# A change to a kernel

A Trainium2 kernel in Tile. Each change is traced through the code before it is run; then its result is given, and at the end why.

## The inputs

From the reference program:

~~~python
D_MODEL = 1024
BATCH = 1
SEQ = 1024
DEPTH = 2
CTX_LEN = 256
GRID_W = 64
N_MIXERS = 3
MIXER_POOL = 0
MIXER_ATTN = 1
MIXER_RET = 2
POOL_WINDOWS = (2, 4, 8, 16)
POOL_GROUP = D_MODEL // 4
ATTN_HEADS = 8
ATTN_KV_HEADS = 2
ATTN_HEAD_DIM = D_MODEL // ATTN_HEADS
ATTN_GROUP = ATTN_HEADS // ATTN_KV_HEADS
Q_BLOCK = 128
ROPE_THETA = 10000.0
RET_HEADS = 4
RET_DK = D_MODEL // RET_HEADS
RET_DV = 2 * D_MODEL // RET_HEADS
RET_CHUNK = 128
D_FF = 2816
CONV_WIDTH = 3
EPS = 1e-6
kernel_name = 'hybrid_pool_gqa_retention_convffn_dit'
_drawn_inputs = setup_inputs
def setup_inputs(seed: int = 0) -> dict:
    key = jax.random.key(seed)
    ks = jax.random.split(key, 22)
    n_pool, n_attn, n_ret = _layer_counts()
    d = D_MODEL
    def nrm(k, shape):
        return jax.random.normal(k, shape, jnp.float32)
    def w(k, shape, fan_in, gain=1.0):
        return nrm(k, shape) * (gain * fan_in ** -0.5)
    def ones_noise(k, shape):
        return 1.0 + 0.05 * nrm(k, shape)
    decay_base = jnp.asarray(np.log(2.0 ** (5 + np.arange(RET_HEADS)) - 1.0).astype(np.float32))
    return {
        'x': nrm(ks[0], (BATCH, SEQ, d)),
        'c': nrm(ks[1], (BATCH, d)),
        'ctx': nrm(ks[2], (BATCH, CTX_LEN, d)),
        'c_ctx': nrm(ks[3], (d,)),
        'ada_w': w(ks[4], (DEPTH, d, 6 * d), d, 0.5),
        'ada_b': 0.01 * nrm(ks[5], (DEPTH, 6 * d)),
        'norm_w': ones_noise(ks[6], (DEPTH, 2, d)),
        'pool_w': w(ks[7], (n_pool, 4, POOL_GROUP, POOL_GROUP), POOL_GROUP),
        'pool_b': 0.01 * nrm(ks[8], (n_pool, d)),
        'pool_scale': ones_noise(ks[9], (n_pool, d)),
        'attn_w_qkv': w(ks[10], (n_attn, d, (ATTN_HEADS + 2 * ATTN_KV_HEADS) * ATTN_HEAD_DIM), d),
        'attn_q_gain': ones_noise(ks[11], (n_attn, ATTN_HEAD_DIM)),
        'attn_k_gain': ones_noise(ks[12], (n_attn, ATTN_HEAD_DIM)),
        'attn_w_o': w(ks[13], (n_attn, ATTN_HEADS * ATTN_HEAD_DIM, d), ATTN_HEADS * ATTN_HEAD_DIM),
        'ret_w_in': w(ks[14], (n_ret, d, 2 * RET_HEADS * RET_DK + 2 * RET_HEADS * RET_DV), d),
        'ret_decay_logit': decay_base[None, None, :] + 0.1 * nrm(ks[15], (n_ret, 2, RET_HEADS)),
        'ret_gn_w': ones_noise(ks[16], (n_ret, RET_HEADS * RET_DV)),
        'ret_w_out': w(ks[17], (n_ret, RET_HEADS * RET_DV, d), RET_HEADS * RET_DV),
        'ffn_w_up': w(ks[18], (DEPTH, d, 2 * D_FF), d),
        'ffn_conv_w': w(ks[19], (DEPTH, CONV_WIDTH, 2 * D_FF), CONV_WIDTH),
        'ffn_conv_b': 0.01 * nrm(ks[20], (DEPTH, 2 * D_FF)),
        'ffn_w_down': w(ks[21], (DEPTH, D_FF, d), D_FF),
    }
def setup_inputs(seed=0):
    import zlib
    import numpy as np
    out = dict(_drawn_inputs(seed))
    spreads = {}
    factors = {'ctx': 8.0,
     'c_ctx': 3.441,
     'ada_b': 3.839,
     'pool_b': 8.0,
     'pool_scale': 3.914,
     'attn_q_gain': 8.0,
     'attn_k_gain': 8.0,
     'ffn_conv_b': 8.0}
    for name, (base, spread) in spreads.items():
        noise = np.random.default_rng([zlib.crc32(name.encode()), seed]).standard_normal(out[name].shape)
        drawn = base * np.exp(spread * noise) if base else spread * noise
        out[name] = __import__('jax').numpy.asarray(drawn.astype(out[name].dtype))
    for name, factor in factors.items():
        out[name] = (out[name] * factor).astype(out[name].dtype)
    return out
~~~

## The kernel

This version passes the check below. Parts that the changes do not touch are left out, as marked.

~~~python
from contextlib import ExitStack
import numpy as np
import concourse.bass as bass
import concourse.tile as tile
from concourse import mybir
from concourse.masks import make_identity
from concourse._compat import with_exitstack
F32 = mybir.dt.float32
F32R = mybir.dt.float32r
AF = mybir.ActivationFunctionType
ALU = mybir.AluOpType
AX = mybir.AxisListType
PSUM = bass.MemoryType.PSUM
DRAM = bass.MemoryType.DRAM
P = 128
# ... lines 16 to 28 left out
GRID_W = 64
# ... lines 30 to 39 left out
def _rope_table():
# ... lines 41 to 43 left out
    row = (pos // GRID_W).astype(np.float32)[:, None] * inv
    col = (pos % GRID_W).astype(np.float32)[:, None] * inv
    t = np.concatenate([np.cos(row), np.cos(col), np.sin(row), np.sin(col)], axis=1)
    return np.ascontiguousarray(t.astype(np.float32))
def _band_table():
# ... lines 49 to 51 left out
    for g, w in enumerate(WINDOWS):
# ... lines 53 to 64 left out
def backbone(ctx: ExitStack, tc: tile.TileContext, io, out: bass.AP):
# ... lines 66 to 76 left out
    cp = ctx.enter_context(tc.tile_pool(name="const", bufs=1))
# ... lines 78 to 84 left out
    mod = cp.tile([P, 2, 6, 2, KT], F32, name="mod")
# ... lines 86 to 93 left out
    def at(kb, *shape, r=False):
        n, o = int(np.prod(shape)), int(round(kb * 1024))
        key = o, n, r
        if key not in placed:
            placed[key] = nc.alloc_sbuf_tensor_at(
                f"a{o}_{n}{'r' if r else ''}", [P, n], F32R if r else F32, offset=arena0 + o).ap()
        v = placed[key]
        if len(shape) == 2:
            v = v.rearrange("p (a b) -> p a b", b=shape[1])
        elif len(shape) == 3:
            v = v.rearrange("p (a b c) -> p a b c", b=shape[1], c=shape[2])
        return v
# ... lines 106 to 144 left out
    def on(t, *fns):
        for fn in fns:
            todo.append((t, len(todo), fn))
# ... lines 148 to 188 left out
    def queue(key, kb, fn):
        loads.append((tenant.get(kb), fn))
# ... lines 191 to 195 left out
    def queue_ada(n, kb):
        def fn():
# ... lines 198 to 200 left out
        queue(n, kb, fn)
# ... lines 202 to 224 left out
    def to_row(src, n, r, ps, stg):
        nc.tensor.transpose(ps[0 : n * KT, 0:P], src, ident)
        nc.vector.tensor_copy(stg[0 : n * KT], ps[0 : n * KT, 0:P])
        nc.sync.dma_start(row_d[r : r + n].rearrange("s (k p) -> (s k) p", p=P), stg[0 : n * KT])
# ... lines 229 to 237 left out
    def turned_rows(row, pt):
        for b in range(2):
            nc.tensor.transpose(pt[:, b * P : (b + 1) * P], row[:, b * P : (b + 1) * P], ident)
        return pt[:, 0:256].rearrange("p (b j r) -> p b j r", b=2, j=4)
    def ada_row(row=None):
        row = arow0() if row is None else row
        nc.vector.tensor_copy(row, bank(7)[:, 0:256])
        arows.append(row)
    arows = []
    def ada_turn(u, pt):
        ptv = turned_rows(arows.pop(), pt)
        bias = adab[0][:, u * 8 : u * 8 + 8].rearrange("p (j b) -> p b j", b=2)
        for s in range(2):
            nc.vector.tensor_tensor(
                out=mod[:, 0, u, s].rearrange("p (j b) -> p b j", b=2), in0=ptv[:, :, :, s], in1=bias, op=ALU.add)
    def scale_cols(l, sub, streams):
        for s in range(streams):
            m = mod[:, l, 3 * sub + 1, s]
# ... lines 256 to 266 left out
    def make_bands():
        o = 0
        for v in (1, 2):
            eng = nc.vector if v == 1 else nc.gpsimd
            eng.tensor_copy(bands[v], bands[0])
            for g, w in enumerate(WINDOWS):
# ... lines 273 to 281 left out
    def window(kt, o, n):
# ... lines 283 to 288 left out
        for i in tiles:
            first = i * P - w // 2 + 1
            a, b = max(first, o), min(i * P + P + w // 2, o + n)
            if a < b:
                parts.append((i, a, b, BOFF[g] - first))
        ps = one()
        for q, (i, a, b, sh) in enumerate(parts):
# ... lines 296 to 299 left out
    def fold_scale(s, kt):
        g, b = divmod(kt, 2)
        hi, lo, a = pwl[s][0][:, g, b], pwl[s][1][:, g, b], mod[:, 0, 1, s, kt : kt + 1]
# ... lines 303 to 306 left out
    def mix_cols():
        for s in range(2):
            nc.vector.tensor_tensor(out=mixa[:, s], in0=mod[:, 0, 2, s], in1=poolscale, op=ALU.mult)
# ... lines 310 to 331 left out
    def shift_a():
        nc.gpsimd.memset(zs, 0.0)
        for s in range(2):
            sh = mod[:, 0, 0, s]
            for g, w in enumerate(WINDOWS):
# ... lines 337 to 366 left out
    tenant.update({kb: "windows" for kb in (112, 116)})
# ... lines 368 to 391 left out
    for q, u in enumerate(units0[:5]):
# ... lines 393 to 409 left out
    for n, i in enumerate((0, 1, 8, 9, 2, 3, 4, 5, 6, 7)):
# ... lines 411 to 414 left out
    for n, i in enumerate((8, 9, 0, 1, 2, 3, 4, 5, 6, 7)):
# ... lines 416 to 432 left out
    def play(pe, acts):
        acts = sorted(acts, key=lambda a: a[0])
        t = n = 0
        for dur, fn in pe:
# ... lines 437 to 439 left out
            fn()
            t += dur
        for _, fn in acts[n:]:
            fn()
# ... lines 444 to 460 left out
    place = {(j, op): slots[4 * j + n] for j in range(2) for n, op in enumerate(PLAIN)}
    place.update({(j, op): slots[(8 * (j - 1) + n) % 12] for j in range(2, NJ) for n, op in enumerate(OPS)})
# ... lines 463 to 525 left out
    def timed(t, gaps, fns):
        return [(t + g, fn) for g, fn in zip(gaps, fns)]
# ... lines 528 to 556 left out
    def queue_up(j):
        for p in range(2):
            def fn(p=p):
# ... lines 560 to 562 left out
            queue((j, p), raw_kb[2 * (j % 2) + p], fn)
# ... lines 564 to 576 left out
    for _, _, fn in sorted(todo, key=lambda e: e[:2]):
        fn()
    def turn_h2(o, kt, pt):
# ... lines 580 to 584 left out
        sc, sh = mod[:, 0, 4, s, kt : kt + 1], mod[:, 0, 3, s, kt : kt + 1]
# ... lines 586 to 611 left out
    ada5_rows = [(0.2, lambda: ada_turn(5, bank(7)[:, 256:512])), (0.1, lambda: to_row(mod[:, 0, 5], 2, 0, bank(7), at(145, P)))]
    pe, end, use = turns[:3], {}, {}
    rest = turns[3:]
    def put(items, j=None, p=None, every=0, also=()):
        also = list(also)
        t0 = span(pe)
        for n, item in enumerate(items):
            pe.append(item)
            if every and rest and n % every == every - 1:
                pe.append(rest.pop(0))
            if also:
                pe.append(also.pop(0))
# ... lines 624 to 656 left out
    acts += [(t_lat + 2 + n, lambda m=m: t0_hi(m)) for n, m in enumerate((1, 0, 2, 3))]
    acts += [(t_lat + 6 + n, lambda m=m: t0_lo(m)) for n, m in enumerate((1, 0, 2, 3))]
    for j, t in ((0, end0), (1, end1)):
        acts += ctx_acts(j, end[j, "Gb"], end[j, "Vb"]) + lat_acts(j, t - 0.7 + 1.3 * j, t - 0.7, t + 4 + 1.2 * j)
    acts += [(t_raw + 0.1 * n, lambda op=op: w0_make(1, op)) for n, op in enumerate(PLAIN)]
    t_made = 0
    for j in range(2, NJ):
        if j < last:
            acts.append((max(t_made, use[j, "a11"][0] - 9) + 0.01, lambda j=j: w0_load(j + 1)))
        for n, op in enumerate(OPS):
# ... lines 667 to 669 left out
            acts.append((t, lambda j=j, op=op: w0_make(j, op)))
# ... lines 671 to 676 left out
    wd0 = Ring((at(a, D, r=True), at(b, D, r=True)) for a, b in ((80, 84), (88, 92), (124, 112), (116, 132)))
    g0_raw = Ring(at(o, 512) for o in (108, 110, 144, 146))
    g0_sp = Ring(hl(o, 512) for o in (120, 137, 64, 68))
    x0_in = Ring(at(o, D) for o in (76, 128))
    g2rows = [at(72, D), at(56, D)]
    dw_raw, dg_raw, d0 = {}, {}, {}
    def d0_wload(n):
        if n < len(seq0):
            dw_raw[n] = raw()
            nc.sync.dma_start(dw_raw[n], io["ffn_w_down"][0, seq0[n][1] * P : (seq0[n][1] + 1) * P])
    def d0_gload(n):
        if n < len(seq0):
            g, f = seq0[n]
            tiles = GROUPS0[g]
            dg_raw[n] = g0_raw()[:, 0 : len(tiles) * P]
            a = 0
            while a < len(tiles):
                m = 1
                while a + m < len(tiles) and tiles[a + m] == tiles[a] + m:
                    m += 1
                nc.sync.dma_start(dg_raw[n][:, a * P : (a + m) * P], g0_d[f][:, tiles[a] * P : (tiles[a] + m) * P])
                a += m
    def d0_split(n):
        if n < len(seq0):
            w, u = dw_raw.pop(n), dg_raw.pop(n)
            ws, gs = wd0(), tuple(x[:, 0 : u.shape[1]] for x in g0_sp())
            split(*gs, u, nc.vector)
            split(*ws, w)
            d0[n] = ws, gs
    def d0_next(n):
        d0_split(n)
        d0_wload(n + 4)
        d0_gload(n + 4)
    def d0_items(n, a):
        g, f = seq0[n]
        i = GROUPS0[g][a]
        def mm(half):
            (wh, wl), (gh, gl) = d0[n]
            c = half * 512
            mm3(bank(BANKS0[i][half]), gh[:, a * P : (a + 1) * P], gl[:, a * P : (a + 1) * P], wh[:, c : c + 512],
                wl[:, c : c + 512], f == 0, f == last)
        return [(T3, lambda half=half: mm(half)) for half in range(2)]
    xin0 = {}
    def x0_get(i):
        xin0[i] = x0_in()
        nc.sync.dma_start(xin0[i], x1_d[i * P : (i + 1) * P])
    def d0_out(i, half):
        c = half * 512
        v = tm(i, c, c + 512)
        nc.vector.tensor_tensor(out=v, in0=bank(BANKS0[i][half]), in1=g2rows[int(i >= NLT)][:, c : c + 512], op=ALU.mult)
        nc.vector.tensor_tensor(out=v, in0=v, in1=xin0[i][:, c : c + 512], op=ALU.add)
    rows = {2: 2, 5: 3}
    accs = [at(32 + 4 * s, D) for s in range(4)] + [at(92, D)]
    arow = [[at(o + 4 * q, D) for q in range(2)] for o in (48, 84)]
    ada_list = [(u, k) for u in range(6) for k in range(KT)]
    ADA0 = 3 * KT
    small = Ring((None,))
    def acc_of(u, s):
        return accs[2 * u + s if u < 2 else 0 if u == 2 else 4]
    def ada_row1(n):
        return arow[n >= ADA0][n % 2]
    def ada_load(n):
        u, k = ada_list[n]
        nc.sync.dma_start(ada_row1(n), ada_w[1, k * P : (k + 1) * P, u * D : (u + 1) * D])
    def ada_op(n):
        u, k = ada_list[n]
        streams = 2 if u < 2 else 1
        def op(s):
            acc, cc, wt = acc_of(u, s), c_t[:, k, s : s + 1], ada_row1(n)
            if n < ADA0 and k == 0:
                nc.vector.tensor_scalar(out=acc, in0=wt, scalar1=cc, scalar2=None, op0=ALU.mult)
            elif n < ADA0:
                nc.vector.scalar_tensor_tensor(out=acc, in0=wt, scalar=cc, in1=acc, op0=ALU.mult, op1=ALU.add)
            else:
                nc.gpsimd.tensor_scalar(out=wt if k else acc, in0=wt, scalar1=cc, scalar2=1.0, op0=ALU.mult, op1=ALU.mult)
            if n >= ADA0 and k:
                return
            if s == streams - 1 and n + 2 not in (ADA0, ADA0 + 1, len(ada_list), len(ada_list) + 1):
                ada_load(n + 2)
        return [lambda s=s: op(s) for s in range(streams)]
# ... lines 757 to 763 stand in the diff
            for s, acc in enumerate(av):
                for j in range(4):
                    nc.tensor.matmul(
                        ps[32 * j : 32 * j + 32], ones[:, s], acc[:, j * 256 : (j + 1) * 256],
                        start=s == 0, stop=s == streams - 1, tile_position=(0, 32 * j))
            nc.vector.tensor_copy(row, ps)
        def turn():
            ptv = turned_rows(row, small())
            for s in range(streams):
                nc.vector.tensor_tensor(out=mod[:, 1, u, s].rearrange("p (j b) -> p b j", b=2), in0=ptv[:, :, :, s],
                                        in1=bias, op=ALU.add)
            if u in (1, 4):
# ... lines 776 to 782 stand in the diff
    wq = {2: hl(0, KT, 512), 0: hl(32, KT, 512), 1: (at(80, KT, 512, r=True), at(64, KT, 512, r=True))}
    h1s = [hl(148, KT, P), hl(96, KT, P)]
    xh_, xf_ = at(104, D), at(108, D)
    kth, ktl = hl(112, KVH, TOK)
    NH = HEADS + KVH
    qks = [at(132 + 5 * q, NH, HD) for q in (2, 0)]
    qtmp, qtmp7 = at(137, NH, HD), at(40, NH, HD)
    vlat, vc = at(TM + 32, NLT, KVH * HD), at(156, NT - NLT, KVH * HD)
    css = [at(158 + 0.5 * q, 2, 64) for q in range(2)]
    wraws = {}
    wq_raw = Ring(at(o, D) for o in (96, 100, 148, 152))
    def wq_load(cg, q):
        wt = (wq_raw if cg == 2 else raw)().rearrange("p (k f) -> p k f", k=2)
        nc.sync.dma_start(wt, w_qkv[:, 2 * q : 2 * q + 2, cg * 512 : (cg + 1) * 512])
        wraws[cg, q] = wt
    def wq_split(cg, q, eng=None):
        hi, lo = (w[:, 2 * q : 2 * q + 2] for w in wq[cg])
        split(hi, lo, wraws.pop((cg, q)), eng)
    def stream(i):
        return int(i >= NLT)
    def norm_a(i, xh):
        nc.scalar.activation(xh, tm(i), AF.Square, accum_out=st[:, 0, i : i + 1])
        rstd_a(st[:, 0, i : i + 1], D, st[:, 2, i : i + 1])
    def norm_b(i, xh):
        rstd_b(st[:, 0, i : i + 1], D, *(st[:, q, i : i + 1] for q in range(1, 4)))
        nc.scalar.activation(xh, tm(i), AF.Copy, scale=st[:, 2, i : i + 1])
    def turn_half(i, l, sub, hf, xh, f, pt, on_act=False):
        s = stream(i)
        for q in range(4):
            nc.tensor.transpose(pt[:, q * P : (q + 1) * P], xh[:, (4 * hf + q) * P : (4 * hf + q + 1) * P], ident)
        for q in range(4):
            kt = 4 * hf + q
            o, sc, sh = (f[:, kt * P : (kt + 1) * P], mod[:, l, 3 * sub + 1, s, kt : kt + 1],
                         mod[:, l, 3 * sub, s, kt : kt + 1])
            if on_act:
                nc.scalar.activation(o, pt[:, q * P : (q + 1) * P], AF.Identity, scale=sc, bias=sh)
            else:
                nc.vector.tensor_scalar(out=o, in0=pt[:, q * P : (q + 1) * P], scalar1=sc, scalar2=sh,
                                        op0=ALU.mult, op1=ALU.add)
    def turn_tile(i, l, sub, xh, f, hi, lo, banks, on_act=False):
        for hf in range(2):
            turn_half(i, l, sub, hf, xh, f, banks(), on_act)
        split(hi, lo, f.rearrange("p (k t) -> p k t", k=KT))
    def prep_a(i):
        if i < NLT:
            nc.sync.dma_start(x2_d[i * P : (i + 1) * P], tm(i))
        norm_a(i, xh_)
    def rope_in(i):
        nc.sync.dma_start(css[i % 2].rearrange("p a b -> p (a b)"), io["rope"][i * P : (i + 1) * P])
    def prep_s(i):
        norm_b(i, xh_)
    def prep_b(i, hf, pt, on_act=False):
        turn_half(i, 1, 0, hf, xh_, xf_, pt, on_act)
        if hf:
            split(*h1s[i % 2], xf_.rearrange("p (k t) -> p k t", k=KT), None if i else nc.vector)
    def prep_items(i, banks, on_act=False):
        return [(0.45, lambda hf=hf: prep_b(i, hf, banks(), on_act)) for hf in range(2)]
    mmb = Ring(bank(b) for b in (4, 0, 1, 2, 3))
    def project(i, cg, bank_=None):
        hh, hlo = h1s[i % 2]
        wh, wl = wq[cg]
        qk = qks[i % 2]
        ps = []
        def mm(k):
            if not k:
                ps.append(mmb() if bank_ is None else bank_)
            mm3(ps[0], hh[:, k], hlo[:, k], wh[:, k], wl[:, k], k == 0, k == KT - 1)
        def evac():
            if cg < 2:
                nc.scalar.copy(qk[:, 4 * cg : 4 * cg + 4].rearrange("p h d -> p (h d)"), ps[0])
            else:
                nc.scalar.copy(qk[:, HEADS:NH].rearrange("p h d -> p (h d)"), ps[0][:, 0:256])
                nc.scalar.copy(vlat[:, i] if i < NLT else vc[:, i - NLT], ps[0][:, 256:512])
        return [(T3, lambda k=k: mm(k)) for k in range(KT)] + [(0, evac)]
    def shape_qk(i, which, part):
        lat = i < NLT
        h0, h1 = (0, HEADS) if which == "q" else (HEADS, NH)
        nh = h1 - h0
        qk = qks[i % 2]
        qv, tmp = qk[:, h0:h1], (qtmp7 if i == NLT - 1 and which == "q" else qtmp)[:, h0:h1]
# ... lines 863 to 911 left out
    def shape_acts(i, which, *times):
        return [(t, lambda p=p: shape_qk(i, which, p)) for p, t in enumerate(times[: 3 if i < NLT else 2])]
# ... lines 914 to 924 left out
    acts += [(base + 60 + n, lambda i=i: x0_get(i)) for n, i in enumerate(outs0[:2])]
    ada_ops = {u: [op for n, e in enumerate(ada_list) if e[0] == u for op in ada_op(n)] for u in range(6)}
# ... lines 927 to 933 left out
    for g, tiles in enumerate(GROUPS0):
# ... lines 935 to 937 left out
        for f in range(end_f):
            n = n0 + f
            acts.append((span(pe) + 2.7 * (n == 1), lambda n=n: d0_next(n + 2)))
            if g == 2 and f == end_f - 1:
                acts.append((span(pe) + 0.01, lambda n=n: d0_next(n + 3)))
# ... lines 943 to 947 left out
        if g == 2:
            tail = span(pe)
            acts.append((tail, lambda: d0_next(n0 + NJ - 1)))
# ... lines 951 to 953 left out
        else:
            for f in range(end_f, NJ):
                acts.append((span(pe) + 1.4 * (f - end_f), lambda n=n0 + f: d0_next(n + 2)))
        for a, i in enumerate(tiles):
# ... lines 958 to 963 left out
    small.n = 0
    acts += [(ta + 8 + 4.5 * n, op) for n, op in enumerate(op for u in range(3) for op in ada_ops[u])]
    acts += [(tb + 3, lambda: setattr(small, "items", [bank(4), bank(5)]))]
    acts += [(tc_ + 3, lambda: setattr(small, "items", [bank(2), bank(3)]))]
    for u, t in enumerate((tb + 12, tb + 60, tc_ + 10)):
        acts += [(t + 9 * n, fn) for n, fn in enumerate(ada_reduce(u))]
# ... lines 970 to 1017 left out
        for o, n in parts:
            mm3(psum[:, par * TOK + o : par * TOK + o + n], qh[:, h], ql[:, h],
                kth[:, kv, o : o + n], ktl[:, kv, o : o + n], True, True)
    def soft_max(u, h):
        par = h % 2
        pb, s_ = probs[(4 * u + h) % len(probs)], stt[:, 4 * (u % 2) + h]
        nc.vector.tensor_scalar(out=pb, in0=psum[:, par * TOK : (par + 1) * TOK], scalar1=-1.0, scalar2=None,
                                op0=ALU.mult, op1=ALU.min, accum_out=s_[:, 0:1])
    def soft_exp(u, h):
        pb, s_ = probs[(4 * u + h) % len(probs)], stt[:, 4 * (u % 2) + h]
        nc.scalar.activation(pb, pb, AF.Exp, scale=-1.0, bias=s_[:, 0:1], accum_out=s_[:, 1:2])
    def soft_div(u, h):
        pb, s_ = probs[(4 * u + h) % len(probs)], stt[:, 4 * (u % 2) + h]
        nc.vector.reciprocal(s_[:, 2:3], s_[:, 1:2])
        nc.gpsimd.tensor_scalar(out=pb, in0=pb, scalar1=s_[:, 2:3], scalar2=1.0, op0=ALU.mult, op1=ALU.mult)
    turned = {}
    def turn_p(n):
        u, k = divmod(n, NT)
        pt = ptb()
        for h in range(NHG):
            nc.tensor.transpose(pt[:, h * P : (h + 1) * P], probs[(4 * u + h) % len(probs)][:, k * P : (k + 1) * P], ident)
        turned[n] = pts()
        split(*turned[n], pt, nc.vector)
    def pv(n):
        u, k = divmod(n, NT)
        i, kv = divmod(u, KVH)
        ph, pl = turned.pop(n)
        mm3(bank(7), vh[:, k, kv * HD : (kv + 1) * HD], vl[:, k, kv * HD : (kv + 1) * HD], ph, pl, k == 0, k == NT - 1)
        if k == NT - 1:
            nc.scalar.copy(tm(i, kv * 512, (kv + 1) * 512), bank(7))
    wos = {}
    def wo_load(k):
        wos[k] = woraw()
        nc.sync.dma_start(wos[k], io["attn_w_o"][0, k * P : (k + 1) * P])
    def wo_split(k):
        split(woh[:, k], wol[:, k], wos.pop(k))
    def v_split(a, b, src):
        split(vh[:, a:b], vl[:, a:b], src, nc.vector)
    LOOK = 3
    TS, TT = 2.5 * T3, 0.44
    i7 = NLT - 1
    p70, p71 = project(i7, 0), project(i7, 1, bank(7))
    pe += project(i7, 2) + [(0.9, lambda: turn_q(i7 - 2, ptb))] + p70 + p71[:7] + [(0.2, lambda: turn_k(i7, ptb()))] + p71[7:]
    ahead = [(0, h) for h in range(NHG)] + [(1, 0), (1, 1)]
    for n, e in enumerate(ahead):
        t = span(pe) + TS
        pe += [(TS, lambda e=e: score(*e))]
        acts += [(t - 0.1, lambda e=e: soft_max(*e))]
        if n < 5:
            acts += [(t, lambda e=e: soft_exp(*e)), (t + 2.4, lambda e=e: soft_div(*e))]
    acts += shape_acts(i7, "k", base + 5.3, base + 6.5, base + 7)
    acts += [(base + 6, lambda: q_split(0)), (base + 11.5, lambda: q_split(1)), (base + 7.5, lambda: v_split(0, NLT, vlat)),
             (base + 14.1, lambda: v_split(NLT, NT, vc)), (base + 16.7, lambda: shape_qk(i7, "q", 0))]
    pe += [(TT, lambda n=n: turn_p(n)) for n in range(LOOK)]
    play(pe, acts)
    osp = [hl(96, KT, P), hl(140, KT, P)]
    grow, g2r, xr = at(104, D), at(128, D), at(148, D)
    def out_split(i):
        split(*osp[i % 2], tm(i).rearrange("p (h t) -> p h t", h=KT))
    def xr_load(i):
        nc.sync.dma_start(xr, x2_d[i * P : (i + 1) * P])
    def out_begin():
        row_in(grow, 2)
        out_split(0)
        xr_load(0)
        nc.scalar.activation(st[:, 3, 0:1], eps, AF.Sqrt)
    heads = {7: 1, 0: 2, 2: 3, 5: 0}
    NTOT = NU * NT
    small.items = ptb.items
    for q in range(2):
        ada_load(ADA0 + q)
    def ada_add(n):
        nc.gpsimd.tensor_tensor(out=accs[4], in0=accs[4], in1=ada_row1(n), op=ALU.add)
        if n + 2 < len(ada_list):
            ada_load(n + 2)
    extra = {}
    slots = [n for n in range(NT, NTOT) if n % NT in (4, 8)]
    for n, t in zip(range(ADA0, len(ada_list)), slots):
        u, k = ada_list[n]
        extra[t] = ada_ops[u][k]
# ... lines 1098 to 1104 stand in the diff
    side[NTOT - NT] = out_begin
    side.update(zip((4, 6, 7, 9, 11, 13), [lambda: shape_qk(i7, "q", 1)] + rope_ops(i7, "q")))
    for n in range(NTOT):
        u, k = divmod(n, NT)
        if n + LOOK < NTOT:
            turn_p(n + LOOK)
        new = []
        if k in heads:
            h = heads[k]
            us = u + (2 if h < 2 else 1)
            if us < NU:
                score(us, h)
                new.append((us, h))
        pv(n)
        for e in pend:
            soft_exp(*e)
        divs, pend = pend, []
        for e in new:
            soft_max(*e)
        for e in divs:
            soft_div(*e)
        pend = new
        if k == 0 and u + 2 < NU:
            q_split(u + 2)
        if n in side:
            side[n]()
        if n in extra:
            extra[n]()
        if u in wo_at and k == 1:
            wo_load(wo_at[u])
        if u in wo_at and k == 6:
            wo_split(wo_at[u])
    h3 = {0: (at(112, KT, 512, r=True), at(0, KT, 512, r=True)), 512: (at(16, KT, 512, r=True), at(152, KT, 512, r=True))}
    xh_ = at(132, D)
    mmb = Ring(bank(b) for b in (0, 1, 2, 3))
    tp = Ring(bank(b) for b in (4, 5, 6, 7))
    def out_half(i, half):
        oh, ol = osp[i % 2]
        ps = mmb()
        c = half * 512
        for k in range(KT):
            mm3(ps, oh[:, k], ol[:, k], woh[:, k, c : c + 512], wol[:, k, c : c + 512], k == 0, k == KT - 1)
        v = tm(i, c, c + 512)
        nc.vector.tensor_tensor(out=v, in0=ps, in1=grow[:, c : c + 512], op=ALU.mult)
        nc.vector.tensor_tensor(out=v, in0=v, in1=xr[:, c : c + 512], op=ALU.add)
    late_lo = []
    def turn3(i):
        f = tm(i)
        for hf in range(2):
            turn_half(i, 1, 1, hf, xh_, f, tp())
        hi, lo = (h[:, :, (i % 4) * P : (i % 4 + 1) * P] for h in h3[i // 4 * 512])
        if i == NLT - 2:
            late_lo.append(lambda: nc.vector.tensor_tensor(
                out=lo, in0=f.rearrange("p (k t) -> p k t", k=KT), in1=hi.bitcast(F32), op=ALU.subtract))
            nc.scalar.copy(hi, f.rearrange("p (k t) -> p k t", k=KT))
        else:
            split(hi, lo, f.rearrange("p (k t) -> p k t", k=KT), nc.vector if i == NLT - 1 else None)
    HK = KT // 2
    g_d = dram.tile([NJ, P, LAT], F32, name="g_d")
    w_up1 = io["ffn_w_up"][1].rearrange("(k p) f -> p k f", p=P)
    raws = Ring(at(o, D) for o in (168, 172, 208, 212))
    sf_early, sf_late = ([at(o, HK, P) for o in q] for q in ((172, 174, 144, 146), (128, 130, 108, 110)))
    gate_w = [hl(16, KT, P), hl(152, KT, P)]
    gate_early = [tuple(at(o, KT, P, r=True) for o in q) for q in ((108, 128), (136, 168))]
    value_early = hl(96, KT, P)
    sum_w = [[hl(o, HK, P) for o in (96, 100, 104, 136, 196)], [hl(o, HK, P) for o in (200, 148, 132, 180, 176)]]
    s1c = [at(140, 512), at(142, 512)]
    vsum, rsum = at(144, 512), at(146, 512)
    cs1 = (at(188, LAT), at(192, LAT))
    tfs = [at(40 + 16 * m, HK, 512) for m in range(4)]
    tsp = [(at(32 + 16 * m, HK, 512, r=True), at(40 + 16 * m, HK, 512, r=True)) for m in range(4)]
    feat = tm_lat.rearrange("p i (k t) -> p i k t", k=KT)
    xs = {1: tuple(h[:, :HK] for h in h3[0]), 2: tuple(h[:, HK:] for h in h3[0]), 3: tuple(h[:, HK:] for h in h3[512]),
          5: tsp[0], 6: tsp[1], 7: tsp[2], 4: tsp[3]}
    wraw = {}
    def w_load(j):
        for part in range(2):
            wraw[j, part] = raws().rearrange("p (k f) -> p k f", k=KT)
            c = part * DFF + j * P
            nc.sync.dma_start(wraw[j, part], w_up1[:, :, c : c + P])
# ... lines 1185 to 1278 left out
    for i in range(NLT):
# ... lines 1280 to 1294 left out
        if i == NLT - 2:
            split(*value_early, wraw[0, 1])
            for fn in w_sums(1)[:2]:
                fn()
    for fn in w_sums(1)[2:]:
        fn()
# ... lines 1301 to 1319 left out
    acts += [(14 + 0.1 * n, lambda m=m, q=q: t_hi(m, q)) for n, (m, q) in enumerate(((1, 0), (0, 0), (1, 1), (0, 1)))]
    acts += [(18.5, lambda: t_lo(1, nc.vector)), (18.6, lambda: t_lo(0, nc.vector))]
    acts += [(18.7, lambda: w_split(1, 3)), (18.8, lambda: w_split(1, 0)), (18.9, lambda: w_load(2)), (20, lambda: w_split(1, 4)), (20.1, lambda: w_split(2, 5))]
    acts += [(19 + 0.1 * n, lambda m=m, q=q: t_hi(m, q)) for n, (m, q) in enumerate(((2, 0), (2, 1), (3, 0), (3, 1)))]
# ... lines 1324 to 1326 left out
    for j in range(2, NJ):
        t = end[j - 2, 4]
        for q in range(4):
            acts.append((t + (5.05 + 0.6 * (q - 2) if j == 2 and q > 1 else 0.3 + 0.01 * q), lambda j=j, q=q: w_sums(j)[q]()))
        for q, which in enumerate((5, 1, 0, 2, 3, 4)):
            if j > 2 or q:
                acts.append((t + 4.4 + 0.6 * q, lambda j=j, which=which: w_split(j, which)))
        if j + 1 < NJ:
            acts.append((t + 0.1, lambda j=j: w_load(j + 1)))
# ... lines 1336 to 1383 left out
    for g, tiles in enumerate(GROUPS):
        m = len(tiles)
        tail = 2 if g < len(GROUPS) - 1 else 4
        for f in range(NJ - tail):
            n = g * NJ + f
            acts.append((t, lambda n=n: (dn_split(n + AHEAD), dn_load(n + AHEAD + 4))))
# ... lines 1390 to 1392 left out
            for q, a in todo_:
                for half in range(2):
                    pe.append((T3, lambda q=q, a=a, half=half: dn_mm(q, a, half)))
# ... lines 1396 to 1398 left out
        for n in range(g * NJ + NJ - tail, g * NJ + NJ):
            acts.append((t + 1.36 * (n % NJ - NJ + tail), lambda n=n: (dn_split(n + AHEAD), dn_load(n + AHEAD + 4))))
        for a, i in enumerate(tiles):
            for half in range(2):
                for n in range(g * NJ + NJ - tail, g * NJ + NJ):
                    pe.append((T3, lambda n=n, a=a, half=half: dn_mm(n, a, half)))
                t = span(pe)
                acts.append((t + 0.05, lambda i=i, half=half: dn_out(i, half)))
# ... lines 1407 to 1428 left out
~~~

## The check

Each version is built for the chip and then run in the instruction-level simulator with its race detector on. The run must end, and the outputs must be finite and agree with the reference within bounds. A version can fail by a data race, a semaphore race, a deadlock, NaN or inf, wrong values, a read of memory that it has not written, or a refusal by the build. The simulator fills memory that was never written with NaN and refuses most reads of bytes that still belong to an earlier tile. Tile gives a tile its slot at its first write; tiles of one tag take their slots in the order in which the code first writes them, while other ready work may be reordered; a deadlock over slots is found when the kernel is built. The race detector takes semaphore waits and drains, with what follows from them, as order. Queue order serves between TensorE's matmuls and transposes, except in the row-tile case below; on another engine it does not order a compute instruction's write after an earlier compute instruction's read, whatever the distance. It also counts as data races, when nothing orders them, two engines on one PSUM bank and 32-partition quadrant, reads included; two matmuls from different row tiles of one tiling mode into one bank and quadrant; and two Pool instructions in which different Q7 cores both read or both write the same 16 partitions, the cores being counted from each operand's start partition. A wait on an engine's compute instruction covers its earlier compute instructions. Most reads of SBUF or PSUM bytes last written under another tensor's name are refused, padding included.

## Change 1, to the kernel above

~~~diff
--- before.py
+++ after.py
@@ -757,7 +757,7 @@
     def ada_reduce(u):
         streams = 2 if u < 2 else 1
         av = [acc_of(u, s) for s in range(streams)]
-        row = av[0][:, 0:256]
+        row = av[0][:, 0:256] if u < 3 else at(136, 256)
         bias = adab[1][:, u * 8 : u * 8 + 8].rearrange("p (j b) -> p b j", b=2)
         def add_up():
             ps = small()[:, 0:256]
@@ -776,7 +776,7 @@
                 scale_cols(1, u // 3, streams)
         r = [add_up, turn]
         if u in rows:
-            r.append(lambda: to_row(mod[:, 1, u, 0], 1, rows[u], small(), av[0][:, 256 : 256 + P]))
+            r.append(lambda: to_row(mod[:, 1, u, 0], 1, rows[u], small(), av[0][:, 256 : 256 + P] if u < 3 else at(147, P)))
         return r
     NQKV = (HEADS + 2 * KVH) * HD
     w_qkv = io["attn_w_qkv"][0].rearrange("(k p) f -> p k f", p=P)
@@ -1098,7 +1098,7 @@
         if k:
             extra[t + 1] = lambda n=n: ada_add(n)
         if k == KT - 1:
-            extra.update({t + 2 + m: fn for m, fn in enumerate(ada_reduce(u))})
+            extra.update({t + 2 + 4 * m: fn for m, fn in enumerate(ada_reduce(u))})
     wo_at = {2: 0, 4: 1, 6: 2, 8: 3, 10: 4, 13: 5, 14: 6, 15: 7}
     pend = [ahead[5]]
     side = {n: lambda i=i, hf=hf: turn_q(i, ptb, (hf,)) for n, i, hf in ((1, i7 - 1, 0), (3, i7 - 1, 1), (16, i7, 0), (19, i7, 1))}
~~~

### Trace

1. The hunks, in order.
 - Hunk 1: in `ada_reduce`, `row` becomes `at(136, 256)` for u = 3, 4, 5: 1 KiB at 136 to 137, formerly the head of `accs[4]` at 92.
 - Hunk 2: the staging of `to_row` for u = 5 becomes `at(147, P)`: 512 bytes from 147.
 - Hunk 3: the functions of `ada_reduce(u)` go to keys `t + 2 + 4 * m` of `extra`, formerly `t + 2 + m`.

2. Does the new `row` overlap a live buffer? `qks` is `at(132 + 5 * q, NH, HD)`. Tile i7 = 7 uses `qks[1]`, at 132, with 10 heads of 512 bytes: 132 to 137. Its heads 8 and 9, the K heads, occupy 136 to 137, exactly the new range. The last printed use of them is `turn_k(i7, ptb())`, put into `pe` before the loop over n. The Q heads, still shaped at side keys 4 to 13, end at 136. Within the loop the K heads are finished; `qtmp` starts at 137 and the later `xh_` at 132 ends at 136. The homes of `probs`, `pts` and `woraw` are in left-out lines, so this overlap can be closed only against printed buffers.

3. Who writes `row` under its own name? `nc.vector.tensor_copy(row, ps)` in `add_up` writes all 256 columns, and `turned_rows(row, small())` reads two blocks of 128 from the same handle. The key `(136 * 1024, 256, False)` gives one tensor for every u. The write precedes the read provided both functions are called.

4. Staging at 147: `qks[0]`, at 142, ends at 147, and `xr` begins at 148. `hl(140, KT, P)` may reach 148, but `osp[1]` serves only odd tiles, after the loop; `out_begin` calls `out_split(0)`. `to_row` copies to `stg[0 : n * KT]` before its DMA reads it, with the same name. No printed use conflicts.

5. Now the keys of hunk 3. The tile list `(0, 1, 8, 9, 2, ..., 7)` and `vc` of `NT - NLT` tiles give NT = 10 with KT = 8. `slots` holds n from 10 on with `n % NT in (4, 8)`: 14, 18, 24, 28, 34, 38, 44, 48, 54, 58, and so on. `ADA0 = 3 * KT` = 24, so entries 24 to 47 are zipped with the first 24 slots, eight for each u.
 - u = 3, k = 0: t = 14, `extra[14]` is the multiply, with no add.
 - u = 3, k = 1: t = 18, and `extra[19]` is `ada_add`.
 - u = 3, k = 7: t = 48, `extra[48]` the multiply, `extra[49]` the add; then the update sets `extra[50] = add_up` and `extra[54] = turn`.

6. Is key 54 free? The next trip is u = 4, k = 0, with t = 54. It executes `extra[t] = ada_ops[u][k]`, a plain assignment into the same dict, so it replaces `turn` of u = 3. Before the change `turn` stood at 51, which no slot holds.

7. The other groups. For u = 4, k = 7 falls on slot index 15, t = 88: `add_up` at 90, `turn` at 94. Index 16 is u = 5, k = 0 at t = 94, which overwrites again. For u = 5, k = 7 is index 23, t = 128: keys 130, 134 and 138. The zip ends there, so all three survive, and with NU = 16 (`wo_at` reaches 15) they lie below NTOT = 160. Two of the three `turn` functions are lost.

8. Does anything else write what they would have written? `turn` writes `mod[:, 1, u, s]`, and for u = 4 it also calls `scale_cols(1, u // 3, streams)`. The other printed writer of columns, `ada_turn`, writes `mod[:, 0, u, s]` only. The loop calls `extra[n]()` once per n, so a replaced function is never run. `mod` is a tile of the constant pool; no printed line fills it, though lines after its allocation are left out.

9. Who reads the missing columns? `turn3(i)` calls `turn_half(i, 1, 1, ...)`, which takes `sc = mod[:, 1, 4, 0, kt]` and `sh = mod[:, 1, 3, 0, kt]`. These are the `scalar1` and `scalar2` of the `tensor_scalar` into `f`. Both are bytes that no printed instruction has written. In the simulator they hold NaN, which would then run through `h3` and the whole layer 1 feed-forward.

10. Remaining places: `add_up` for u = 3 at 50 still reads `accs[4]` before the overwrite by u = 4, k = 0 at 54, and Tile or the printed call order supplies that sequence. The operands of `tensor_copy` and of the transposes remain legal: PSUM to SBUF on VectorE, SBUF into TensorE.

11. Weighing: the new buffers at 136 and 147 look sound against printed code, with some residual doubt. The lost `turn` calls of u = 3 and u = 4 are certain on every schedule. The first consequence should be the read of unwritten `mod` columns in `turn_half` for layer 1, sub 1; NaN at the output would be its later appearance, and wrong finite values would need an unseen fill of `mod`. The forecast is a failure by a read of memory never written.

Verdict before the run: it reads memory that it has not written, or goes out of bounds (chance of passing: 3 in 100).

### Result

The version read memory that it had not written, or went out of bounds.

~~~text
RuntimeError: Attempt to read data for sbuf tensor mod_74 (id: 14) accessed memory that's uninitialized
~~~

## Trying a fix

Steps 6 to 9 already found it. `mod_74` is `mod`, whose columns for u = 3 and u = 4 stay unwritten because slots 54 and 94 replace `turn`. A repair must give every reduce function a key outside `slots`; a step of three keeps the spreading.

~~~diff
--- before.py
+++ after.py
@@ -1099,5 +1099,5 @@
             extra[t + 1] = lambda n=n: ada_add(n)
         if k == KT - 1:
-            extra.update({t + 2 + 4 * m: fn for m, fn in enumerate(ada_reduce(u))})
+            extra.update({t + 2 + 3 * m: fn for m, fn in enumerate(ada_reduce(u))})
     wo_at = {2: 0, 4: 1, 6: 2, 8: 3, 10: 4, 13: 5, 14: 6, 15: 7}
     pend = [ahead[5]]
~~~

The keys become 50 and 53, 90 and 93, then 130, 133 and 136. None is a used slot or the key of an add, so all three `turn` functions and the last `to_row` run, the latter before `out_begin` at 150. The remaining risk is that `row` at 136 or the staging at 147 meets a buffer placed in left-out lines, such as `probs` or `pts`, between its write and its read. The shorter gap makes that less likely. Chance of passing: 80 in 100.

The patched version passed the check.

The pass confirms that all the `turn` functions now run in the simulator; the patched version was not run on a chip. The patch cures the fault and gives up only part of the wider spacing. The buffers at 136 and 147 had no run of their own. "every reduce function a key outside `slots`" is too strong: keys 134 and 138 are in `slots` yet survived, as the zip ends at 128. Keys of `ada_add` are also to be avoided.

## Why change 1 failed

A dict key holds one function, so a later assignment to it silently drops the earlier one; the rule comes from the code. Before the change, `t + 2 + m` protected these lines, because it put `turn` at 51 and 91, which are free. A chip would be harmed too: the program lacks those writes, so scale and shift would be leftover bytes (not run).

The trace in hindsight. Steps 6 and 7 decided it: a key is reassigned for u = 3 and again for u = 4, and a recount of the slots agrees. Step 9 is right that unwritten bytes hold NaN in the simulator, but the run did not bear out "which would then run through `h3`": the read itself was refused, so nothing ran through. Step 2 left the homes of `probs`, `pts` and `woraw` open because they are in left-out lines; the patched version keeps the buffers at 136 and 147 and passed, which settles that doubt for the simulator only. Step 8's doubt, whether an unseen line fills `mod`, is closed by the message. Step 4's claim that `osp[1]` serves only after the loop rests on left-out lines. No second fault showed.

To carry over. When a change respaces functions stored under computed keys in a dict, list every key over all trips, the last trip of one group against the first of the next, and look for a plain assignment that replaces an earlier entry.
